# A change to a kernel

A Trainium2 kernel in raw Bass. Each change is traced through the code before it is run; then its result is given, and at the end why.

## The inputs

From the reference program:

~~~python
D_MODEL = 1024
BATCH = 1
SEQ = 2048
DEPTH = 2
DEC_BATCH = 1
DEC_SEQ = 256
PAST_LEN = 128
N_MIXERS = 2
N_ATTN_LAYERS = (DEPTH + 1) // 2
N_FNET_LAYERS = DEPTH // 2
DA_HEADS = 8
DA_HEAD_DIM = D_MODEL // DA_HEADS // 2
DA_V_DIM = 2 * DA_HEAD_DIM
FN_GROUPS = 8
FN_GROUP_DIM = D_MODEL // FN_GROUPS
Q_BLOCK = 128
EPS = 1e-6
SUBLN_EPS = 1e-5
LAMBDA_STD = 0.1
kernel_name = "diffattn_fnet_interleaved_encoder"
_drawn_inputs = setup_inputs
def setup_inputs(seed: int = 0) -> dict:
    key = jax.random.key(seed)
    ks = jax.random.split(key, 16)
    D = D_MODEL
    na, nf = N_ATTN_LAYERS, N_FNET_LAYERS
    nrm = jax.random.normal
    return {
        "x_prompt": nrm(ks[0], (BATCH, SEQ, D), jnp.float32),
        "x_sample": nrm(ks[1], (DEC_BATCH, DEC_SEQ, D), jnp.float32),
        "attn_norm": 1.0 + 0.01 * nrm(ks[2], (na, D), jnp.float32),
        "attn_w_in": nrm(ks[3], (na, D, 4 * D), jnp.float32) * D ** -0.5,
        "attn_lambda_q1": LAMBDA_STD * nrm(ks[4], (na, DA_HEAD_DIM), jnp.float32),
        "attn_lambda_k1": LAMBDA_STD * nrm(ks[5], (na, DA_HEAD_DIM), jnp.float32),
        "attn_lambda_q2": LAMBDA_STD * nrm(ks[6], (na, DA_HEAD_DIM), jnp.float32),
        "attn_lambda_k2": LAMBDA_STD * nrm(ks[7], (na, DA_HEAD_DIM), jnp.float32),
        "attn_subln": 1.0 + 0.01 * nrm(ks[8], (na, DA_V_DIM), jnp.float32),
        "attn_w_out": nrm(ks[9], (na, D, D), jnp.float32) * D ** -0.5,
        "fnet_norm": 1.0 + 0.01 * nrm(ks[10], (nf, D), jnp.float32),
        "fnet_w_in": nrm(ks[11], (nf, D, 2 * D), jnp.float32) * D ** -0.5,
        "fnet_w_out": nrm(ks[12], (nf, D, D), jnp.float32) * D ** -0.5,
        "final_norm": 1.0 + 0.01 * nrm(ks[13], (D,), jnp.float32),
    }
def setup_inputs(seed=0):
    import zlib
    import numpy as np
    out = dict(_drawn_inputs(seed))
    spreads = {}
    factors = {'attn_norm': 5.878,
     'attn_lambda_k1': 3.78,
     'attn_lambda_q2': 3.988,
     'attn_subln': 8.0,
     'fnet_norm': 8.0,
     'final_norm': 5.483}
    for name, (base, spread) in spreads.items():
        noise = np.random.default_rng([zlib.crc32(name.encode()), seed]).standard_normal(out[name].shape)
        drawn = base * np.exp(spread * noise) if base else spread * noise
        out[name] = __import__('jax').numpy.asarray(drawn.astype(out[name].dtype))
    for name, factor in factors.items():
        out[name] = (out[name] * factor).astype(out[name].dtype)
    return out
~~~

## The kernel

This version passes the check below. Parts that the changes do not touch are left out, as marked.

~~~python
import math
from contextlib import ExitStack
import numpy as np
import concourse.bass as bass
from concourse import mybir
F32 = mybir.dt.float32
F32R = mybir.dt.float32r
ALU = mybir.AluOpType
ACT = mybir.ActivationFunctionType
AX_X = mybir.AxisListType.X
P = 128
D = 1024
KB = D // P
S_PROMPT, S_SAMPLE = 2048, 256
T = S_PROMPT + S_SAMPLE
HEADS = 8
HD = 64
GROUP = 512
GROUPS = [(t, min(GROUP, T - t)) for t in range(0, T, GROUP)]
# ... lines 20 to 26 left out
def wait(eng, sem, value):
    if not (isinstance(value, int) and value <= 0):
        eng.wait_ge(sem, value)
def hold(eng, held, sem, value):
    eng.wait_ge(sem, value)
    eng.sem_inc(held, 1)
def f32(ap):
    return ap.bitcast(F32)
class Memory:
    def __init__(self, nc, stack, tag):
        self.nc, self.tag = nc, tag
        self.stack = stack.enter_context(ExitStack())
        self.sems = []
        stack.callback(self.clear)
    def sb(self, name, shape, dt=F32):
        return self.stack.enter_context(self.nc.sbuf_tensor(f"{self.tag}_{name}", shape, dt))
    def ps(self, name, shape, dt=F32):
        return self.stack.enter_context(self.nc.psum_tensor(f"{self.tag}_{name}", shape, dt))
    def sem(self, name):
        self.sems.append(self.nc.alloc_semaphore(f"{self.tag}_{name}"))
        return self.sems[-1]
    def clear(self):
        self.nc.clear_and_free_semaphores(self.sems)
# ... lines 50 to 56 left out
        self.fence = stack.enter_context(nc.sbuf_tensor("arena", [P, ARENA // 4], F32))
# ... lines 58 to 66 left out
def attend_ahead(b, qk_hi, qk_lo, consts):
    S, PAIR = S_PROMPT, 2 * P
    loads = []
    for n in range(2):
        key = qk_hi[HEADS, HD * n:HD * n + HD, 0:S]
        loads += [(b["ka"][0:HD, n], key), (b["ka"][HD:P, n], key)]
    loads.append((b["kb"][0:HD], qk_lo[HEADS, 0:HD, 0:S]))
    loads.append((b["kb"][HD:], consts["position"]))
    hi, lo = (x[0, :, 0:PAIR].rearrange("(n p) t -> p n t", p=HD) for x in (qk_hi, qk_lo))
    loads += [(b["qa"][0:HD], hi), (b["qa"][HD:P], lo), (b["qb"][0:HD], hi)]
    loads += [(b["qb"][HD:, n], consts["penalty"][0, :, 0:PAIR]) for n in range(2)]
    loads += [(b["diag"][:], consts["diag"][0]), (b["ident_r"][:], consts["ident"])]
    return [(f32(dst), src) for dst, src in loads]
# ... lines 80 to 87 left out
def rows_gate_ahead(b, gate):
    return (b["g_in"][:], half_unit(gate, 0))
def whole(ap):
    return ap.rearrange("p a b -> p (a b)")
def rows_branch_ahead(b, branch, n):
    return (b["b_in"][:, n], half_unit(branch, n))
# ... lines 94 to 102 left out
def fourier_ahead(b, w_dram, consts):
    loads = [(b["slices"][:, g].rearrange("p k t -> p (k t)")[:, :D], w_dram[g * P:(g + 1) * P, :]) for g in range(4)]
    return loads + [(b["chan"][:], consts["chan"])]
def alibi_constants():
# ... lines 107 to 114 left out
    return {"ident": np.eye(P, dtype=np.float32),
# ... lines 116 to 118 left out
def three_pass(pe, out, a_hi, a_lo, b_hi, b_lo, ks, first=True, last=True):
    mm = None
    for n, k in enumerate(ks):
        pe.matmul(out, a_hi(k), b_hi(k), start=first and n == 0, stop=False)
# ... lines 123 to 129 stand in the diff
    with ExitStack() as stack:
        m = Memory(nc, stack, tag)
        xh = m.sb("xh", [P, KB, T], F32R)
        xl = m.sb("xl", [P, KB, T], F32R)
        xr = arena.at("ia_xr", 0, [P, ROWS, D])
        h = arena.at("ia_h", 16 * KIB, [P, 2, KB, P])
        squares = arena.at("ia_squares", 24 * KIB, [P, D])
        raw = m.sb("raw", [P, 2, KB, P])
# ... lines 138 to 147 stand in the diff
        acc = m.ps("acc", [P, 8, GROUP])
        consts_in, consts_set = m.sem("consts_in"), m.sem("consts_set")
        x_in = [m.sem(f"x_in{s}") for s in range(ROWS)]
        row_sums, rooted, inverted, scaled = m.sem("row_sums"), m.sem("rooted"), m.sem("inverted"), m.sem("scaled")
        turned, normed, x_hi = m.sem("turned"), m.sem("normed"), m.sem("x_hi")
        x_lo, x_lo_pool = m.sem("x_lo"), m.sem("x_lo_pool")
        raw_in = [m.sem(f"raw_in{u}") for u in range(2)]
# ... lines 155 to 161 stand in the diff
        def lo_of_pool(t):
            return t % 2 == 1 and t > ALONE
# ... lines 164 to 168 left out
        N_SPLIT = NG * sections[0][0]
        def units(eng, between=None):
            for n, (g, u) in enumerate(first_units):
                yield n, u, u, g, n % 2, sections[0][1], sections[0][2], u, 32 * (n // 2)
            blocks0, stores = 0, 0
            for no, (blocks, kind, dest) in enumerate(sections):
                per = 32 if kind == "split" else 16
                done = 2 if no == 0 else 0
                with eng.Fori(0, (blocks - done) // 2) as j:
# ... lines 178 to 190 left out
        with nc.Block() as block:
            @block.sync
            def _(sp):
                loaded, split_stores = 0, []
                def between(no, stores):
                    split_stores.append(stores)
                    if no == 1:
                        for s in range(2):
                            sp.wait_ge(stored[s], split_stores[0])
                        sp.wait_ge(copied, 16 * len(copies))
                        for dst, src in ahead:
                            sp.dma_start(dst, src).then_inc(ahead_in, 16)
                for unit, blk, u, g, s, kind, dest, _, _ in units(sp, between):
                    if isinstance(unit, int) and unit < BEGUN and loaded < NT:
                        upto = min(EARLY + 2 * unit + 4, NT)
                        for t in range(loaded, upto):
                            wait(sp, turned, t - ROWS + 1)
                            sp.dma_start(xr[:, t % ROWS], rows_of(source, t)).then_inc(x_in[t % ROWS], 16)
                            if t == 0:
                                sp.dma_start(ident[:], ident_dram).then_inc(consts_in, 16)
                                sp.dma_start(norm_w[:], norm_dram).then_inc(consts_in, 16)
                        loaded = upto
                        if loaded == NT:
                            for dst, src in copies:
                                sp.dma_start(dst, src).then_inc(copied, 16)
                    t0, n = GROUPS[g]
                    sp.wait_ge(out_hi, unit + 1)
                    sp.dma_start(dest[0][bass.ds(blk, 1), :, t0:t0 + n].rearrange("a p t -> p (a t)"),
                                 stage[:, s, :n]).then_inc(stored[s], 16)
                    if kind == "split":
# ... lines 221 to 228 stand in the diff
                w_view = w_dram.rearrange("a (k p) n -> p (a k) n", p=P)
                def load(b, u):
# ... lines 231 to 274 left out
            def _(pe):
                pe.wait_ge(consts_in, 32)
                def turn(t):
                    pe.wait_ge(scaled, t + 1)
                    wait(pe, normed, t - 1)
# ... lines 280 to 312 left out
            def _(act):
# ... lines 314 to 321 left out
                def token_high(t):
                    act.wait_ge(normed, t + 1)
                    act.activation(xh[:, :, t * P:(t + 1) * P], h[:, t % 2], ACT.Copy).then_inc(x_hi, 1)
                for n, blk, u, g, s, kind, dest, _, slot_stores in units(act):
# ... lines 326 to 333 left out
                    wait(act, stored[s], slot_stores)
# ... lines 335 to 338 left out
            def _(dve):
# ... lines 340 to 346 left out
                def scale_columns(t):
# ... lines 348 to 351 left out
                    dve.tensor_tensor(h[:, t % 2], x_tile(t), norm_w[:, :, None].to_broadcast([P, KB, P]),
                                      ALU.mult).then_inc(normed, 1)
# ... lines 354 to 357 left out
                for n, blk, u, g, s, kind, dest, _, slot_stores in units(dve):
# ... lines 359 to 370 left out
                    wait(dve, stored[s], slot_stores)
                    dve.tensor_tensor(stage[:, 2 + s, :width].bitcast(F32R), acc[:, bank(n, g), :width], stage[:, s, :width],
                                      ALU.subtract).then_inc(out_lo, 1)
def load_lambda(m, sp_sem):
    return dict(vec=m.sb("lam_vec", [P, 4, HD]), prod=m.sb("lam_prod", [P, 2, HD]),
                dot=m.sb("lam_dot", [P, 2]), exps=m.sb("lam_exps", [P, 2]), neg=m.sb("lam_neg", [P, 1]),
                loaded=sp_sem, dotted=m.sem("lam_dotted"), exped=m.sem("lam_exped"), done=m.sem("lam_done"))
def lambda_load(sp, lam, vectors):
    for n, v in enumerate(vectors):
        sp.dma_start(lam["vec"][:, n], v.to_broadcast([P, HD])).then_inc(lam["loaded"], 16)
def lambda_dots(dve, lam):
    dve.wait_ge(lam["loaded"], 64)
    dve.tensor_tensor(lam["prod"][:], lam["vec"][:, 0::2], lam["vec"][:, 1::2], ALU.mult).then_inc(lam["dotted"], 1)
    dve.wait_ge(lam["dotted"], 1)
    dve.tensor_reduce(lam["dot"][:], lam["prod"][:], AX_X, ALU.add).then_inc(lam["dotted"], 1)
def lambda_exps(act, lam):
    act.wait_ge(lam["dotted"], 2)
    act.activation(lam["exps"][:], lam["dot"][:], ACT.Exp).then_inc(lam["exped"], 1)
def lambda_negative(dve, lam):
    dve.wait_ge(lam["exped"], 1)
# ... lines 391 to 397 stand in the diff
    NC = NB // 4
    HALF = 2 * GROUP
# ... lines 400 to 406 left out
    with ExitStack() as stack:
        m = Memory(nc, stack, "pa")
        ka = [first["ka"], m.sb("ka1", [P, 2, S], F32R)]
        kb = [[first["kb"], m.sb("kb01", [HD + ALIBI, S], F32R)],
              [m.sb(f"kb1{n}", [HD + ALIBI, S], F32R) for n in range(2)]]
        qa = [first["qa"], m.sb("qa1", [P, 2, PAIR], F32R)]
        qb = [first["qb"], m.sb("qb1", [HD + ALIBI, 2, PAIR], F32R)]
        diag = [first["diag"], m.sb("diag1", [P, P], F32R)]
        vt = m.sb("vt", [P, T])
        vv = m.sb("vv", [P, NB + 2, P])
        p0 = m.sb("p0", [P, 4, S])
# ... lines 418 to 423 stand in the diff
        kb_s = m.sb("kb_s", [HD + ALIBI, 2, SHORT], F32R)
        qa_s = m.sb("qa_s", [P, 2, SHORT], F32R)
        qb_s = m.sb("qb_s", [HD + ALIBI, 2, SHORT], F32R)
        diag_s = m.sb("diag_s", [P, P], F32R)
# ... lines 428 to 449 stand in the diff
        squared, summed, rooted = m.sem("squared"), m.sem("summed"), m.sem("rooted")
        inverted, normalised, gated = m.sem("inverted"), m.sem("normalised"), m.sem("gated")
# ... lines 452 to 466 left out
        o_copied = m.sem("o_copied")
        o_stored = [m.sem(f"o_stored{n}") for n in range(2)]
# ... lines 469 to 475 stand in the diff
            order += [(t, "v", t - 1)] if 1 <= t <= NC + 1 else []
        UNITS = len(order)
# ... lines 478 to 498 left out
        def step_parts(h, q):
            first, scored = is_first(h), not is_past(h)
# ... lines 501 to 516 left out
        with nc.Block() as block:
            @block.sync
            def _(sp):
# ... lines 520 to 523 left out
                def load_k(h, hs, n):
                    sp.dma_start(f32(ka[hs][0:HD, n]), row(qk_hi, HEADS + h, HD * n, HD, 0, S)).then_inc(k_in[hs][n], 16)
                    sp.dma_start(f32(ka[hs][HD:P, n]), row(qk_hi, HEADS + h, HD * n, HD, 0, S)).then_inc(k_in[hs][n], 16)
                    sp.dma_start(f32(kb[hs][n][0:HD]), row(qk_lo, HEADS + h, HD * n, HD, 0, S)).then_inc(k_in[hs][n], 16)
                def load_q(h, g):
                    s, t0 = g % 2, g * PAIR
                    sp.dma_start(f32(qa[s][0:HD]), maps(qk_hi, h, t0, PAIR)).then_inc(q_in[s], 16)
                    sp.dma_start(f32(qa[s][HD:P]), maps(qk_lo, h, t0, PAIR)).then_inc(q_in[s], 16)
                    sp.dma_start(f32(qb[s][0:HD]), maps(qk_hi, h, t0, PAIR)).then_inc(q_in[s], 16)
                    for n in range(2):
                        sp.dma_start(f32(qb[s][HD:, n]), row(consts["penalty"], h, 0, ALIBI, t0, PAIR)).then_inc(q_in[s], 16)
                    sp.dma_start(f32(diag[s][:]), row(consts["diag"], h, 0, P, 0, P)).then_inc(q_in[s], 16)
                def load_sample(h):
# ... lines 537 to 540 left out
                    for n in range(2):
                        sp.dma_start(f32(qb_s[HD:, n]), row(consts["penalty"], h, 0, ALIBI, 0, SHORT)).then_inc(sample_in, 16)
                    sp.dma_start(f32(diag_s[:]), row(consts["diag"], h, 0, P, 0, P)).then_inc(sample_in, 16)
                def load_v(h):
                    sp.dma_start(vt[:], row(v_dram, h, 0, P, 0, T)).then_inc(v_in, 16)
                sp.dma_start(f32(kb[0][1][0:HD]), row(qk_lo, HEADS, HD, HD, 0, S)).then_inc(k_in[0][1], 16)
                sp.dma_start(f32(kb[0][1][HD:]), consts["position"]).then_inc(k_in[0][1], 16)
                load_q(0, 1)
                sp.dma_start(ident[:], consts["ident"]).then_inc(consts_in, 16)
                load_v(0)
                for n in range(2):
                    sp.dma_start(f32(kb[1][n][HD:]), consts["position"]).then_inc(consts_in, 16)
                    sp.dma_start(f32(kb_s[HD:, n]), consts["position"][:, 0:SHORT]).then_inc(consts_in, 16)
                def step(h, hs, q):
# ... lines 555 to 560 left out
                    if parts["out"]:
                        g, back = OUT_AT[q]
                        hold(sp, sp_held, o_copied, OUTS * (h - back) + g + 1)
                        if g < NP:
                            sp.dma_start(row(o_dram, h - back, 0, P, g * PAIR, PAIR), o_out[:, g % 2]).then_inc(o_stored[g % 2], 16)
                        else:
                            sp.dma_start(row(o_dram, h - back, 0, P, T0, SHORT), o_out_s[:]).then_inc(short_stored, 16)
# ... lines 568 to 577 left out
                        load_sample(h)
                    if is_first(h) and 8 <= q < 8 + len(copies):
# ... lines 580 to 585 stand in the diff
                            sp.dma_start(dst, src).then_inc(unit_in, 16)
                        sp.dma_start(row_w[:], subln).then_inc(unit_in, 16)
                        for dst, src in ahead:
                            sp.dma_start(dst, src).then_inc(ahead_in, 16)
                    if is_last(h) and q == NB - 1:
                        sp.wait_ge(scores, SCORES * (HEADS - 1) + 4 * (NB - 2))
                        sp.dma_start(ahead_gate[0], ahead_gate[1]).then_inc(gate_in, 16)
# ... lines 593 to 596 left out
                sp.wait_ge(copied, 16 * len(copies))
                sp.wait_ge(ahead_in, 16 * len(ahead))
# ... lines 599 to 719 left out
            def _(act):
# ... lines 721 to 735 left out
                def exponential(h, q, j):
# ... lines 737 to 745 left out
                    act.activation(dst[:, half * HALF:(half + 1) * HALF],
                                   score[:, (4 * q + j) % RING].rearrange("p a b -> p (a b)"), ACT.Exp,
                                   bias=neg_max[:, q % 2, n:n + 1], scale=SCALE,
                                   accum_out=half_sum[:, q % 2, n, half:half + 1]).then_inc(exps, 1)
# ... lines 750 to 798 left out
            def _(dve):
# ... lines 800 to 807 left out
                def negative(h, q, n):
                    dve.wait_ge(halves_max, SCORES * h + 4 * q + 2 * n + 2)
                    dve.tensor_scalar(neg_max[:, q % 2, n:n + 1], half_max[:, q % 2, n, 0:1],
                                      half_max[:, q % 2, n, 1:2], -SCALE, ALU.max, ALU.mult).then_inc(maxima, 1)
# ... lines 812 to 817 left out
                def inverse_sums(h, q):
# ... lines 819 to 827 left out
                    dve.reciprocal(inv_sum[:, par], row_sum[:, par]).then_inc(inverses, 1)
# ... lines 829 to 858 left out
                dve.memset(ones[:], 1.0).then_inc(tail_set, 1)
# ... lines 860 to 863 left out
                for n in range(2):
                    dve.wait_ge(rooted, n + 1)
                    for c in range(2):
                        dve.reciprocal(sq[:, n, c], sq[:, n, c]).then_inc(inverted, 1)
# ... lines 868 to 900 left out
def project_rows(nc, tag, w_dram, branch, gate, residual, out, ident_dram=None, subln=None, columns=None, column_norm=None, final_norm=None, first=None, branches=1, ahead=(), columns_last=None, branch_last=None):
    HALF_H = KB // 2
    N_UNITS = 2 * N_PAIRS
    SLOTS = 4
    rms = subln is not None
    NORMED = 2 if rms else 0
    with ExitStack() as stack:
# ... lines 908 to 920 left out
        if rms:
            ones = m.sb("ones", [P, P])
            sq = m.sb("sq", [P, 2, 2, GROUP])
# ... lines 924 to 927 left out
        if columns is not None:
            ident = m.sb("ident", [P, P])
# ... lines 930 to 960 left out
        stored = [m.sem(f"stored{s}") for s in range(SLOTS)]
# ... lines 962 to 979 left out
        with nc.Block() as block:
            @block.sync
            def _(sp):
# ... lines 983 to 1054 left out
                for s in range(SLOTS):
                    sp.wait_ge(stored[s], 16 * ((NT + SLOTS - 1 - s) // SLOTS))
                wait(sp, ahead_in, 16 * len(ahead))
            @block.gpsimd
            def _(pool):
# ... lines 1060 to 1073 left out
                def split_squares(n):
                    pool.wait_ge(squared, n + 1 - NORMED)
                    pool.wait_ge(summed, n - NORMED)
                    pool.tensor_copy(sq_h[:], sq[:, n % 2]).then_inc(sq_hi, 1)
                    pool.wait_ge(sq_hi, n - SPLIT + 1)
                    pool.tensor_tensor(sq_l[:], sq[:, n % 2], f32(sq_h[:]), ALU.subtract).then_inc(sq_lo, 1)
# ... lines 1080 to 1090 left out
            def _(pe):
# ... lines 1092 to 1104 left out
                def multiply(t, half, heads=range(KB)):
                    s, at, cols = (t // 2) % 2, slice((t % 2) * P, (t % 2) * P + P), slice(half * GROUP, (half + 1) * GROUP)
                    mm = three_pass(pe, acc[:, t % 2, half], lambda k: ah[:, s, k, at], lambda k: al[:, s, k, at],
                                    lambda k: wh[:, k, cols], lambda k: wl[:, k, cols], heads,
                                    first=heads[0] == 0, last=heads[-1] == KB - 1)
# ... lines 1110 to 1135 left out
                for p in range(2, N_PAIRS + 1):
                    t = 2 * p - 2
                    ahead = rms and 2 * p + 3 < N_UNITS
# ... lines 1139 to 1158 left out
            def _(act):
# ... lines 1160 to 1218 left out
                for p in range(2, N_PAIRS + 1):
                    t = 2 * p - 2
                    ahead = rms and 2 * p + 3 < N_UNITS
# ... lines 1222 to 1240 left out
            def _(dve):
# ... lines 1242 to 1244 left out
                if rms:
                    dve.memset(ones[:], 1.0).then_inc(consts_set, 1)
                    dve.wait_ge(consts_set, 3)
                    dve.tensor_copy(ones_r[:], ones[:]).then_inc(consts_set, 1)
# ... lines 1249 to 1259 left out
                def add(t, half):
# ... lines 1261 to 1263 left out
                    rows = x1[:, t % SLOTS, half * GROUP:(half + 1) * GROUP]
                    dve.tensor_tensor(rows, acc[:, t % 2, half], rows, ALU.add).then_inc(added, 1)
# ... lines 1266 to 1268 left out
                def scale_out(t):
                    dve.wait_ge(row_inv, t + 1)
                    if t >= 2:
                        dve.wait_ge(stored[(t - 2) % SLOTS], 16 * ((t - 2) // SLOTS + 1))
# ... lines 1273 to 1310 left out
                for p in range(2, N_PAIRS + 1):
                    t = 2 * p - 2
                    late = rms and 2 * p + 1 < N_UNITS
                    ahead = rms and 2 * p + 3 < N_UNITS
# ... lines 1315 to 1329 left out
                    if ahead:
                        head_inverse(2 * p + 2, 1)
                    row_inverse(t)
                    if ahead:
# ... lines 1334 to 1342 left out
                    scale_out(NT - 1)
                else:
# ... lines 1345 to 1351 stand in the diff
        wh = m.sb("wh", [P, KB, D], F32R)
        wl = m.sb("wl", [P, KB, D], F32R)
        raw = first["raw"]
        h_in = [first["h_in"], m.sb("h_in1", [P, KB, GATE_T])]
        xh = m.sb("xh", [P, 2, KB, GATE_T], F32R)
        xl = m.sb("xl", [P, 2, KB, GATE_T], F32R)
        stage = m.sb("stage", [P, STAGES, GATE_T])
        acc = m.ps("acc", [P, KB, GROUP])
        raw_in = [m.sem(f"raw_in{s}") for s in range(RAW)]
        m.sems.append(h_last)
        ahead_in, zeroed = m.sem("ahead_in"), m.sem("zeroed")
        group_in = [m.sem(f"group_in{s}") for s in range(2)]
        w_hi, w_lo = m.sem("w_hi"), m.sem("w_lo")
# ... lines 1365 to 1371 stand in the diff
        def halves_in(g, u):
            return h_in[g % 2][:, HALF_K * u:HALF_K * u + HALF_K]
        with nc.Block() as block:
            @block.sync
            def _(sp):
                def load_group(g):
                    wait(sp, half_lo, 2 * (g - 2))
                    if g == N_GATE - 1:
                        sp.wait_ge(h_last, 16)
                    sp.dma_start(h_in[g % 2][:], h_dram[:, :, g * GATE_T:(g + 1) * GATE_T].rearrange("k p t -> p k t")).then_inc(
                        group_in[g % 2], 16)
                for k in range(RAW, KB):
                    wait(sp, w_lo, k - RAW + 1)
                    sp.dma_start(raw[:, k % RAW], w_dram[k * P:(k + 1) * P, :]).then_inc(raw_in[k % RAW], 16)
# ... lines 1386 to 1388 left out
                for g in range(N_GATE):
                    for b in range(KB):
                        unit = KB * g + b
                        sp.wait_ge(taken, unit + 1)
                        sp.dma_start(dest[b, :, g * GATE_T:(g + 1) * GATE_T], stage[:, unit % STAGES]).then_inc(
                            stored[unit % STAGES], 16)
                        if b == HALF_K and g + 3 < N_GATE:
                            load_group(g + 3)
                        if g == N_GATE - 1 and b == 0:
                            sp.wait_ge(w_lo, KB)
# ... lines 1399 to 1406 stand in the diff
                for k in range(KB):
                    pool.wait_ge(slab_hi, k + 1)
                    pool.tensor_tensor(xl[:, 0, k], h_in[0][:, k], f32(xh[:, 0, k]), ALU.subtract).then_inc(slab_lo, 1)
                for g in range(1, N_GATE):
# ... lines 1411 to 1415 left out
            def _(pe):
                def multiply(g, b, ks):
                    s, cols = g % 2, slice(b * P, (b + 1) * P)
                    mm = three_pass(pe, acc[:, b, :GATE_T], lambda k: wh[:, k, cols], lambda k: wl[:, k, cols],
                                    lambda k: xh[:, s, k], lambda k: xl[:, s, k], ks, first=ks[0] == 0, last=ks[-1] == KB - 1)
# ... lines 1421 to 1436 left out
            def _(act):
# ... lines 1438 to 1441 left out
                def gate(unit):
                    act.wait_ge(products, unit + 1)
                    wait(act, stored[unit % STAGES], 16 * (unit // STAGES))
                    act.activation(stage[:, unit % STAGES], acc[:, unit % KB, :GATE_T], ACT.Silu).then_inc(taken, 1)
# ... lines 1446 to 1479 left out
    S, H = S_PROMPT, S_PROMPT // 4
# ... lines 1481 to 1495 left out
    S = S_SAMPLE
# ... lines 1497 to 1499 left out
    return {k: np.ascontiguousarray(v) for k, v in out.items()}
PAIRS = HEADS // 2
# ... lines 1502 to 1508 stand in the diff
    with ExitStack() as stack:
        m = Memory(nc, stack, "fl")
# ... lines 1511 to 1523 stand in the diff
        middle_r = m.sb("middle_r", [P, 2, KB], F32R)
        short_nyq = m.sb("short_nyq", [P, S_SAMPLE])
        ends = m.sb("ends", [P, 2 * PAIRS])
        mix = m.sb("mix", [P, 4, KB, P])
        g_more = m.sb("g_more", [P, S])
# ... lines 1529 to 1534 stand in the diff
        sample_in = [m.sem(f"sample_in{s}") for s in range(2)]
        mixed, folded, middles = m.sem("mixed"), m.sem("folded"), m.sem("middles")
# ... lines 1537 to 1547 left out
        a_short = spare[:, :4 * (COS + SIN)].rearrange("p (a b c) -> p a b c", a=2, b=2)
        short = spare[:, 4 * (COS + SIN):4 * (COS + SIN) + 8 * S_SAMPLE].rearrange("p (a n b k) -> p a n b k", a=2, n=2, b=2)
# ... lines 1550 to 1561 left out
        units = [("short", part, s) for s in range(2) for part in ("cos", "sin")]
# ... lines 1563 to 1575 left out
        def wait_banks(eng, unit):
            n = unit_no[unit]
            if n < RING:
                eng.wait_ge(w_lo, 3 * N_PREP)
                return
            before = units[n - RING]
            if before[0] in ("short", "tile", "middle"):
                eng.wait_ge(out_lo, rows_units.index(before) + 1)
            elif before[0] == "nyquist":
                eng.wait_ge(nyq_copied, 4)
            elif before[0] == "even":
                eng.wait_ge(x_copied, before[1] + 1)
            else:
                eng.wait_ge(f_done, 4 * before[1] + 4)
        def wait_ring(eng, user):
# ... lines 1591 to 1594 left out
            if before[0] == "short":
                eng.wait_ge(products, unit_no[("short", "sin", before[1])] + 1)
            else:
                eng.wait_ge(products, unit_no[before] + 1)
# ... lines 1599 to 1610 left out
        with nc.Block() as block:
            @block.sync
            def _(sp):
                def load_raw(g):
                    if g >= 4:
                        sp.wait_ge(prepared, g - 3)
                    sp.dma_start(slices[:, g % 4].rearrange("p k t -> p (k t)")[:, :D],
                                 w_dram[g * P:(g + 1) * P, :]).then_inc(raw_in[g % 4], 16)
                def tokens(slot, t0, n, arrived):
                    sp.dma_start(slices[:, slot, :, 0:n], h_dram[:, :, t0:t0 + n].rearrange("k p t -> p k t")).then_inc(arrived, 16)
                sp.dma_start(f32(extra[0:1]), consts["extra"][0:1, :]).then_inc(ends_in, 16)
                sp.dma_start(f32(nyq[:]), consts["nyquist"]).then_inc(ends_in, 16)
                for g in range(4, N_PREP):
                    load_raw(g)
                for part in range(2):
                    sp.dma_start(f32(short[:, part]),
                                 consts["short"][part].rearrange("n (b p) k -> p n b k", p=P)).then_inc(short_in, 16)
# ... lines 1628 to 1650 left out
                for e in range(2):
                    rows = slice(HD * e + 1, HD * e + HD)
                    sp.dma_start(by_sign[1, rows, :, S:T], short_rows[rows, :, 1]).then_inc(short_stored, 16)
# ... lines 1654 to 1657 left out
                for n in range(TB + 1, 2 * TB):
                    load_fold(n)
                    if n == TB + 2:
                        sp.wait_ge(products, unit_no[("middle",)] + 1)
                        for part in range(2):
                            for kind in range(2):
                                sp.dma_start(f32(time_table(part, kind)),
                                             consts["time"][part, kind].rearrange("(b p) k -> p b k", p=P)).then_inc(tables_in, 16)
                sp.wait_ge(products, unit_no[("tile",) + sin_tiles[-1]] + 1)
                for part in range(2):
                    for kind in range(2, 4):
# ... lines 1669 to 1674 stand in the diff
                sp.wait_ge(nyq_copied, 5)
                for e in range(2):
                    sp.dma_start(by_group[1, 0, :, e, 0:S], nyq_rows[e::2]).then_inc(nyq_stored, 16)
                for q in range(PAIRS):
                    sp.wait_ge(f_done, 4 * q + 4)
                    sp.wait_ge(f_ends, 2 * q + 1)
                    sp.dma_start(f_dram[2 * q, :, 0:S], low_tile(q)).then_inc(low_stored[q % 2] if q < PAIRS - 1 else f_last, 16)
                    sp.wait_ge(f_turned, 3 * q + 3)
                    sp.wait_ge(f_ends, 2 * q + 2)
                    for e in range(2):
                        rows = slice(HD * e + 1, HD * e + HD)
                        sp.dma_start(f_dram[2 * q + 1, rows, 0:S], high_tile(q)[rows]).then_inc(
                            high_stored[q % 2] if q < PAIRS - 1 else f_last, 16)
                    if q == PAIRS - 2:
# ... lines 1689 to 1692 left out
                        sp.dma_start(ahead_branch[0], ahead_branch[1]).then_inc(unit_in, 16)
# ... lines 1694 to 1698 left out
                sp.wait_ge(ahead_in, 16 * len(ahead))
            @block.tensor
            def _(pe):
# ... lines 1702 to 1761 left out
                def end_sum(q):
                    rows = slice(0, P) if q < PAIRS else slice(0, HEADS)
# ... lines 1764 to 1769 left out
                def even_transform(q):
                    unit = ("even", q) if q < PAIRS else ("nyquist",)
                    rows = slice(0, P) if q < PAIRS else slice(0, HEADS)
# ... lines 1773 to 1823 left out
            def _(act):
# ... lines 1825 to 1845 left out
                def rows(unit):
                    act.wait_ge(products, unit_no[unit] + 1)
                    out = banks(unit)
                    if unit[0] == "short":
                        s = unit[2]
                        if unit[1] == "cos":
                            dst, src = a_short[:, 0, s, :COS].rearrange("p (h c) -> p h c", h=2), out[:, :, :COS_HALF]
                        else:
                            dst, src = a_short[:, 0, s, COS:], out[:, 0]
                    elif unit[0] == "middle":
                        dst, src = ac[0:1, 0, 2 * TB].rearrange("p (h c) -> p h c", h=2), out[0:1, :, :COS_HALF]
                    elif unit[1] < 2:
                        dst, src = ac[:, 0, 2 * unit[2] + unit[1]].rearrange("p (h c) -> p h c", h=2), out[:, :, :COS_HALF]
# ... lines 1859 to 1862 left out
                def short_cos(q):
                    act.wait_ge(short_done, q + 1)
# ... lines 1865 to 1870 stand in the diff
                high(0, 0)
                rows(("short", "cos", 0))
                rows(("short", "sin", 0))
                high(1, 0)
                rows(("short", "cos", 1))
                rows(("short", "sin", 1))
                for j in range(1, TB):
                    high(0, j)
                    rows(("tile", 0, j - 1))
                    high(1, j)
                    rows(("tile", 1, j - 1))
# ... lines 1882 to 1929 left out
            def _(dve):
# ... lines 1931 to 1965 left out
                def fold_tiles(n):
                    phase, j = fold_order[n]
                    cos = phase == "cos"
                    near, far, first, second = (mix[:, x] for x in range(4))
# ... lines 1970 to 1973 left out
                    dve.tensor_tensor(first, near, far, own).then_inc(folded, 1)
# ... lines 1975 to 1981 left out
                def take(unit):
# ... lines 1983 to 1993 left out
                    elif unit[0] == "middle":
                        hi, lo = (ac[0:1, x, 2 * TB].rearrange("p (h c) -> p h c", h=2) for x in range(2))
                        src = out[0:1, :, :COS_HALF]
                    elif unit[1] < 2:
                        hi, lo = (ac[:, x, 2 * unit[2] + unit[1]].rearrange("p (h c) -> p h c", h=2) for x in range(2))
# ... lines 1999 to 2003 left out
                def short_pair(q):
# ... lines 2005 to 2007 left out
                    dve.tensor_tensor(high, low, sines, ALU.subtract).then_inc(short_taken, 1)
                    dve.wait_ge(short_taken, 2 * q + 1)
# ... lines 2010 to 2015 stand in the diff
                take(("short", "cos", 1))
                take(("short", "sin", 1))
                for j in range(1, TB):
                    fold(j)
                    if j == TB - 1:
# ... lines 2021 to 2061 left out
            def _(pool):
# ... lines 2063 to 2073 left out
                pool.tensor_tensor(whole(rows["g_in"][:]), whole(rows["b_in"][:, 0]), whole(rows["g_in"][:]), ALU.mult).then_inc(unit_gated, 1)
# ... lines 2075 to 2078 left out
def encoder(nc, x_prompt, x_sample, attn_norm, attn_w_in, lq1, lk1, lq2, lk2, attn_subln, attn_w_out,
            fnet_norm, fnet_w_u, fnet_w_gate, fnet_w_out, final_norm, const_in, y_prompt, y_sample):
    def scratch(name, shape):
        return nc.dram_tensor(name, shape, F32, kind="Internal").ap()
    consts = {k: scratch(f"const_{k}", list(v.shape)) for k, v in const_in.items()}
    by_block = [KB, P, T]
    qk_hi, qk_lo = scratch("qk_hi", [2 * HEADS, P, T]), scratch("qk_lo", [2 * HEADS, P, T])
    v, attn_gate, o = scratch("v", by_block), scratch("attn_gate", by_block), scratch("o", by_block)
    x1, normed = scratch("x1", [T, D]), scratch("normed", by_block)
    fnet_gate, f = scratch("fnet_gate", by_block), scratch("f", by_block)
    lam = (lq1, lk1, lq2, lk2)
    attention_tables = ("ident", "position", "penalty", "diag")
# ... lines 2091 to 2112 stand in the diff
    import concourse.bacc as bacc
    from concourse.bass_utils import run_bass_kernel_spmd
    nc = bacc.Bacc("TRN2", target_bir_lowering=False, num_devices=1)
# ... lines 2116 to 2125 left out
    w_in, order = np.asarray(inputs["fnet_w_in"])[0], fourier_order()
    a["fnet_w_u"] = feed("fnet_w_u", w_in[:, :D].T)
    a["fnet_w_gate"] = feed("fnet_w_gate", w_in[:, D:][:, order])
    a["fnet_w_out"] = feed("fnet_w_out", np.asarray(inputs["fnet_w_out"])[:, order])
    const_in = {k: feed(f"table_{k}", v) for k, v in {**alibi_constants(), **fourier_constants()}.items()}
# ... lines 2131 to 2139 left out
~~~

## The check

Each version is built for the chip and then run in the instruction-level simulator with its race detector on. The run must end, and the outputs must be finite and agree with the reference within bounds. A version can fail by a data race, a semaphore race, a deadlock, NaN or inf, wrong values, a read of memory that it has not written, or a refusal by the build. The simulator fills memory that was never written with NaN and refuses most reads of bytes that still belong to an earlier tile.

## Change 1, to the kernel above

~~~diff
--- before.py
+++ after.py
@@ -123,7 +123,7 @@
         pe.matmul(out, a_hi(k), b_lo(k), start=False, stop=False)
         mm = pe.matmul(out, a_lo(k), b_hi(k), start=False, stop=last and n == len(ks) - 1)
     return mm
-def project_resident(nc, tag, w_dram, norm_dram, ident_dram, sections, source, copies, arena, ahead):
+def project_resident(nc, tag, w_dram, norm_dram, ident_dram, sections, source, copies, arena, ahead, stored):
     ROWS = 4
     EARLY = 8
     ALONE = 6
@@ -138,10 +138,10 @@
         wh = m.sb("wh", [P, 2, KB, P], F32R)
         wl = m.sb("wl", [P, 2, KB, P], F32R)
         stage = m.sb("stage", [P, 4, GROUP])
-        ident = m.sb("ident", [P, P])
         norm_w = m.sb("norm_w", [P, KB])
         eps = m.sb("eps", [P, 1])
         one = m.sb("one", [P, 1])
+        ident = m.sb("ident", [P, P])
         square_sum = m.sb("square_sum", [P, ROWS])
         root = m.sb("root", [P, ROWS])
         rstd = m.sb("rstd", [P, ROWS])
@@ -155,7 +155,6 @@
         w_hi, w_lo = m.sem("w_hi"), m.sem("w_lo")
         products = m.sem("products")
         out_hi, out_lo = m.sem("out_hi"), m.sem("out_lo")
-        stored = [m.sem(f"stored{s}") for s in range(2)]
         copied, pool_held = m.sem("copied"), m.sem("pool_held")
         ahead_in = m.sem("ahead_in")
         all_blocks = sum(n for n, _, _ in sections)
@@ -221,8 +220,6 @@
                         sp.wait_ge(out_lo, unit + 1)
                         sp.dma_start(dest[1][bass.ds(blk, 1), :, t0:t0 + n].rearrange("a p t -> p (a t)"),
                                      stage[:, 2 + s, :n]).then_inc(stored[s], 16)
-                for s in range(2):
-                    sp.wait_ge(stored[s], units.stores)
                 sp.wait_ge(ahead_in, 16 * len(ahead))
             @block.gpsimd
             def _(pool):
@@ -391,7 +388,7 @@
     dve.tensor_tensor(lam["neg"][:], lam["exps"][:, 1:2], lam["exps"][:, 0:1], ALU.subtract).then_inc(lam["done"], 1)
     dve.wait_ge(lam["done"], 1)
     dve.tensor_scalar(lam["neg"][:], lam["neg"][:], LAM_INIT, None, ALU.subtract).then_inc(lam["done"], 1)
-def attend(nc, qk_hi, qk_lo, v_dram, o_dram, consts, lam_vectors, copies, first, rows, subln, ahead, ahead_branch, ahead_gate):
+def attend(nc, qk_hi, qk_lo, v_dram, o_dram, consts, lam_vectors, copies, first, rows, subln, ahead, ahead_branch, ahead_gate, gate_stored, gate_stores):
     S, NB = S_PROMPT, S_PROMPT // P
     PAIR = 2 * P
     NP = NB // 2
@@ -418,6 +415,11 @@
         p1 = m.sb("p1", [P, 2, S])
         wt = m.sb("wt", [P, 2, NB, PAIR])
         o_out = m.sb("o_out", [P, 2, PAIR])
+        half_max = m.sb("half_max", [P, 2, 2, 2])
+        neg_max = m.sb("neg_max", [P, 2, 2])
+        half_sum = m.sb("half_sum", [P, 2, 2, 2])
+        row_sum = m.sb("row_sum", [P, 2, 2])
+        inv_sum = m.sb("inv_sum", [P, 2, 2])
         ident = m.sb("ident", [P, P])
         ident_r = first["ident_r"]
         ka_s = m.sb("ka_s", [P, 2, SHORT], F32R)
@@ -428,22 +430,19 @@
         p_s = m.sb("p_s", [P, 2, 2, SHORT])
         wt_s = m.sb("wt_s", [P, 2, SHORT])
         o_out_s = m.sb("o_out_s", [P, SHORT])
-        ones = m.sb("ones", [P, P])
-        sq = m.sb("sq", [P, 2, 2, GROUP])
-        half_max = m.sb("half_max", [P, 2, 2, 2])
-        neg_max = m.sb("neg_max", [P, 2, 2])
-        half_sum = m.sb("half_sum", [P, 2, 2, 2])
-        row_sum = m.sb("row_sum", [P, 2, 2])
-        inv_sum = m.sb("inv_sum", [P, 2, 2])
         max_s = m.sb("max_s", [P, 2, 2])
         neg_s = m.sb("neg_s", [P, 2, 2])
         sum_s = m.sb("sum_s", [P, 2, 2])
         inv_s = m.sb("inv_s", [P, 2, 2])
+        ones = m.sb("ones", [P, P])
         row_w = m.sb("row_w", [P, 1])
         eps = m.sb("eps", [P, 1])
+        lam = load_lambda(m, m.sem("lam_in"))
+        sq = m.sb("sq", [P, 2, 2, GROUP])
         score = m.ps("score", [P, RING, 2, GROUP])
         turned = m.ps("turned", [P, GROUP])
         o_acc = m.ps("o_acc", [P, PAIR])
+        m.sems += gate_stored
         consts_in = m.sem("consts_in")
         ahead_in, unit_in, gate_in = m.sem("ahead_in"), m.sem("unit_in"), m.sem("gate_in")
         tail_set, row_set = m.sem("tail_set"), m.sem("row_set")
@@ -469,7 +468,6 @@
         short_stored = m.sem("short_stored")
         copied = m.sem("copied")
         pool_held, sp_held = m.sem("pool_held"), m.sem("sp_held")
-        lam = load_lambda(m, m.sem("lam_in"))
         order = []
         for t in range(STEPS):
             order += [(t, "w", c) for c in range(1 if t == 1 else NC)]
@@ -580,6 +578,8 @@
                         hold(sp, sp_held, scores, SCORES * h + 4 * q)
                         sp.dma_start(copies[q - 8][0], copies[q - 8][1]).then_inc(copied, 16)
                     if is_last(h) and q == 9:
+                        for stored in gate_stored:
+                            sp.wait_ge(stored, gate_stores)
                         sp.wait_ge(scores, SCORES * (HEADS - 1))
                         sp.wait_ge(o_stored[0], 16 * (NP // 2 * (HEADS - 1) + 1))
                         for dst, src in ahead_branch:
@@ -1345,7 +1345,7 @@
                     take_turned(NT - 1)
 GATE_T = 3 * P
 N_GATE = T // GATE_T
-def project_gate(nc, tag, w_dram, h_dram, dest, first, ahead, h_last):
+def project_gate(nc, tag, w_dram, h_dram, dest, first, ahead, h_last, stored):
     RAW, STAGES = 3, 4
     with ExitStack() as stack:
         m = Memory(nc, stack, tag)
@@ -1365,7 +1365,6 @@
         slab_hi, slab_lo = m.sem("slab_hi"), m.sem("slab_lo")
         half_hi, half_lo = m.sem("half_hi"), m.sem("half_lo")
         products, taken = m.sem("products"), m.sem("taken")
-        stored = [m.sem(f"stored{s}") for s in range(STAGES)]
         HALF_K = KB // 2
         def halves(buffer, g, u):
             return buffer[:, g % 2, HALF_K * u:HALF_K * u + HALF_K]
@@ -1399,8 +1398,6 @@
                             sp.wait_ge(half_lo, 2 * (N_GATE - 2))
                             for dst, src in ahead:
                                 sp.dma_start(dst, src).then_inc(ahead_in, 16)
-                for s in range(STAGES):
-                    sp.wait_ge(stored[s], 16 * KB * N_GATE // STAGES)
                 sp.wait_ge(ahead_in, 16 * len(ahead))
             @block.gpsimd
             def _(pool):
@@ -1502,7 +1499,7 @@
 COS_HALF = 2 * P + PAIRS
 COS = 2 * COS_HALF
 SIN = HEADS * HD
-def fourier_layer(nc, h_dram, w_dram, f_dram, consts, first, rows, ahead, ahead_gate, ahead_branch, f_last):
+def fourier_layer(nc, h_dram, w_dram, f_dram, consts, first, rows, ahead, ahead_gate, ahead_branch, f_last, gate_stored):
     S, H, TB = S_PROMPT, S_PROMPT // 4, S_PROMPT // 4 // P
     RING = 3
     N_PREP = HEADS
@@ -1511,13 +1508,13 @@
         wc = m.sb("wc", [P, 2, KB, COS], F32R)
         ws = m.sb("ws", [P, 2, KB, SIN], F32R)
         asn = m.sb("asn", [P, 2, 2 * TB, SIN], F32R)
+        ac = m.sb("ac", [P, 2, 2 * TB + 1, COS], F32R)
         slices, chan = first["slices"], first["chan"]
         ring_at = (nc.sbuf_base + 31) // 32 * 32
         ring01 = m.sb("ring01", [P, 2, 2, KB, P], F32R)
         ring = [ring01[:, 0], ring01[:, 1], first["ring"][:]]
         low_even, high_even = (nc.alloc_sbuf_tensor_at(f"fl_rows{n}", [P, S], F32, offset=ring_at + 4 * S * n)
                                for n in range(2))
-        ac = m.sb("ac", [P, 2, 2 * TB + 1, COS], F32R)
         extra = m.sb("extra", [P, H], F32R)
         nyq = m.sb("nyq", [P, TB + 1, 2], F32R)
         middle = m.sb("middle", [P, 2, KB])
@@ -1529,6 +1526,10 @@
         ps = m.ps("ps", [P, 8, GROUP])
         ahead_in, unit_in, unit_gated, ends_in, tables_in, short_in = m.sem("ahead_in"), m.sem("unit_in"), m.sem("unit_gated"), m.sem("ends_in"), m.sem("tables_in"), m.sem("short_in")
         raw_in = [m.sem(f"raw_in{s}") for s in range(4)]
+        m.sems += gate_stored
+        def gate_kept(eng):
+            for stored in gate_stored:
+                eng.wait_ge(stored, 16 * KB * N_GATE // len(gate_stored))
         prepared = m.sem("prepared")
         w_hi, w_lo = m.sem("w_hi"), m.sem("w_lo")
         slice_in = m.sem("slice_in")
@@ -1669,6 +1670,7 @@
                         sp.dma_start(f32(time_table(part, kind)),
                                      consts["time"][part, kind].rearrange("(b p) k -> p b k", p=P)).then_inc(tables_in, 16)
                 sp.wait_ge(mixed, mixed_by[-1])
+                gate_kept(sp)
                 sp.dma_start(ahead_gate[0], ahead_gate[1]).then_inc(unit_in, 16)
                 for dst, src in ahead:
                     sp.dma_start(dst, src).then_inc(ahead_in, 16)
@@ -1865,6 +1867,7 @@
                     act.activation(short_rows[:, q, 0], ps[:, 6 + q % 2, 0:S_SAMPLE], ACT.Copy).then_inc(evens, 1)
                 for g in range(N_PREP - 1):
                     weights(g)
+                gate_kept(act)
                 short_high(0)
                 weights(N_PREP - 1)
                 short_high(1)
@@ -2010,6 +2013,7 @@
                     dve.tensor_tensor(low, low, sines, ALU.add).then_inc(short_taken, 1)
                 for g in range(N_PREP):
                     weights(g)
+                gate_kept(dve)
                 fold(0)
                 take(("short", "cos", 0))
                 take(("short", "sin", 0))
@@ -2091,22 +2095,24 @@
     with ExitStack() as stack:
         arena = Arena(nc, stack)
         pa, oa, fg, fl, of = attend_first(arena), rows_first(arena, "oa"), gate_first(arena), fourier_first(arena), rows_first(arena, "of")
+        in_stored = [nc.alloc_semaphore(f"in_stored{n}") for n in range(2)]
+        out_stored = [nc.alloc_semaphore(f"out_stored{n}") for n in range(4)]
         columns_last, rows_last = nc.alloc_semaphore("columns_last"), nc.alloc_semaphore("rows_last")
         project_resident(nc, "ia", attn_w_in, attn_norm, const_in["ident"],
                          [(2 * HEADS, "split", (qk_hi, qk_lo)), (HEADS, "plain", (v,)), (HEADS, "silu", (attn_gate,))],
                          (x_prompt[0], x_sample[0]),
-                         [(consts[k], const_in[k]) for k in attention_tables], arena, attend_ahead(pa, qk_hi, qk_lo, consts))
+                         [(consts[k], const_in[k]) for k in attention_tables], arena, attend_ahead(pa, qk_hi, qk_lo, consts), in_stored)
         attend(nc, qk_hi, qk_lo, v, o, consts, lam,
                [(consts[k], const_in[k]) for k in const_in if k not in attention_tables],
                pa, oa, attn_subln, rows_weights_ahead(oa, attn_w_out), [rows_branch_ahead(oa, o, n) for n in range(2)],
-               rows_gate_ahead(oa, attn_gate))
+               rows_gate_ahead(oa, attn_gate), in_stored, 16 * (2 * 2 * HEADS + 2 * HEADS) * len(GROUPS) // 2)
         project_rows(nc, "oa", attn_w_out, o, attn_gate, lambda t: rows_of((x_prompt[0], x_sample[0]), t),
                      lambda t: x1[t * P:(t + 1) * P, :], ident_dram=const_in["ident"], subln=attn_subln, columns=normed,
                      column_norm=fnet_norm, first=oa, branches=2, ahead=gate_ahead(fg, fnet_w_gate, normed),
                      columns_last=columns_last)
-        project_gate(nc, "fg", fnet_w_gate, normed, fnet_gate, fg, fourier_ahead(fl, fnet_w_u, consts), columns_last)
+        project_gate(nc, "fg", fnet_w_gate, normed, fnet_gate, fg, fourier_ahead(fl, fnet_w_u, consts), columns_last, out_stored)
         fourier_layer(nc, normed, fnet_w_u, f, consts, fl, of, rows_weights_ahead(of, fnet_w_out), rows_gate_ahead(of, fnet_gate),
-                      rows_branch_ahead(of, f, 0), rows_last)
+                      rows_branch_ahead(of, f, 0), rows_last, out_stored)
         project_rows(nc, "of", fnet_w_out, f, fnet_gate, lambda t: x1[t * P:(t + 1) * P, :],
                      lambda t: rows_of((y_prompt[0], y_sample[0]), t), final_norm=final_norm, first=of, branch_last=rows_last)
 def kernel(**inputs):
~~~

### Trace

1. The diff, hunk by hunk.
 - `project_resident` takes `stored` as a parameter. Its own two semaphores and its final `sp.wait_ge(stored[s], units.stores)` go. `ident` moves behind `one`.
 - `attend` takes `gate_stored, gate_stores`. The five small statistics buffers move up. `ones`, `row_w`, `eps`, `lam` come next, and `sq` is now last. `m.sems += gate_stored`, and SP gets a wait at the last head's `q == 9`.
 - `project_gate` takes `stored`, and its final waits go.
 - `fourier_layer` puts `ac` before `ring01` and adds `gate_kept` on SP, ACT and DVE. The semaphores join its `m.sems`.
 - `encoder` allocates `in_stored` (2) and `out_stored` (4) and passes them on.

2. Which stores can outlive `project_resident`? Writers of a slot run `wait(act, stored[s], slot_stores)` or the DVE twin before reusing it, so each reuse needs all earlier stores of that slot. The first trip (unit 0) waits for 0. A split unit adds 32 per slot and a plain one 16. After the last unit, at most the last store of each slot is open, and both are from the "silu" section, so they target `attn_gate`. Each such store reads `stage[:, s]`.

3. Can `load_v(0)` at the start of `attend` read `v` before it is complete? The v section is followed by 8 gate blocks × 5 groups = 40 units, 20 per slot. The first gate unit of each slot waits for a count that includes the last v store of that slot. SP then waits on `out_hi`, so the order reaches SP too. The Trainium skill's DMA page warns that queue order is no completion order and that a shared semaphore with two DMAs in flight misleads at intermediate counts. Here the waits ask for the full total of all stores issued on the slot, so no later one can fill in. `qk_hi` and `qk_lo` are older still and also covered by `split_stores[0]` before the ahead loads.

4. Which bytes of `attend` lie on `stage`? Offsets are from the common start after the arena. In `ia`: `xh` 73,728, `xl` 73,728, `raw`, `wh`, `wl` 8,192 each, so `stage` is 172,032 to 180,224. The move of `ident` is behind it and shifts only `norm_w`, `eps` and `one`.
 In `attend`: `ka1` 16,384; three `kb` 24,576; `qa1` and `qb1` 4,096; `diag1` 512; `vt` and `vv` 18,432; `p0` 32,768; `p1` 16,384; `wt` 32,768; `o_out` 2,048, giving 147,968. The five statistics at 32 each give 148,128. `ident` 512, then `ka_s`, `kb_s`, `qa_s`, `qb_s` 8,192 (with SHORT = 256), `diag_s` 512, `p_s` 4,096, `wt_s` 2,048 and `o_out_s` 1,024 give 164,512. Four small ones give 164,640, `ones` 165,152, `row_w` and `eps` 165,216, `lam` (1,024 + 512 + 96) 166,848. `sq` is 166,848 to 175,040.
 Only `sq` meets `stage`, with 5,184 bytes of slack in front of it. `lam`, filled by DMA near the start, would be the danger and is below.

5. Is `sq` first written after the stores are known complete? SP waits both `gate_stored` before it issues `ahead_branch` with `unit_in`. `sq` holds squares of the branch unit in `rows["b_in"]`, which those DMAs fill, so a writer needs `unit_in`, which SP raises only after the wait. The lines that first write `sq` are left out; printed DVE lines only take its reciprocal, in place, after `rooted`. The data dependency carries the order. `ahead_gate`, the read of `attn_gate`, is at `q == NB - 1`, later on the same SP stream.

6. Does 16 * (2*2*8 + 2*8) * 5 // 2 match? 48 stores per group × 5 groups = 240, 120 per slot, 1,920. By the slots: 160 units alternate, 80 per slot; 40 split units give 80 stores and 40 others 40. The total is 120 × 16 = 1,920. The count is reached exactly, so no hang, and no increment remains when `attend` clears them at exit. `ia`'s own clear no longer touches these semaphores while stores are open.

7. `project_gate`: ACT waits `16 * (unit // STAGES)` before a slot's reuse, so four stores at most remain, to `fnet_gate`. Count: 8 × 6 = 48 units, 12 per slot, 192. `gate_kept` asks 16 * 8 * 6 // 4 = 192. It matches.

8. Where is `fg`'s `stage`? `wh` and `wl` 65,536, `h_in1` 12,288 gives 77,824, `xh` and `xl` 49,152 gives 126,976. `stage` is 126,976 to 133,120.
 In `fl`: `wc` 2 × 8 × 520 × 4 = 33,280; `ws` to 66,048; `asn` to 98,816; `ac` 2 × 9 × 520 × 4 = 37,440 to 136,256. `ring01` starts at 136,256, clear of the stage. In the old order it would have covered 98,816 to 131,584 and been hit by early writes. Only `ac[:, 1, 4..7]` now overlaps.

9. Who writes `ac` early? `take` on DVE writes both lo rows, and `rows` on ACT the hi rows. `gate_kept(dve)` stands before `fold(0)` and the first `take`, and `gate_kept(act)` before any `rows`. The weight passes in front of them serve the prepared matrices.
 What of the alias `spare`, whose definition is left out, since SP loads `short` into it before `gate_kept(sp)`? `a_short` takes 4 × 1,032 floats and `short` 2,048 more, 24,704 bytes. If it is `ac` from its start, `short` ends at 123,520, 3,456 bytes below the stage; in `asn` or `wc` it is lower. `short_rows`, written by ACT after `short_done`, follows `gate_kept(act)` in any case. `extra` and `nyq` sit after `ring01`.

10. Does `ring_at` still name `ring01`? It is read from `nc.sbuf_base` immediately before `ring01`, and two rows of 8,192 bytes fit in its 32,768. The alias moves with it.

11. DRAM: `rows_gate_ahead(of, fnet_gate)` is issued on SP directly after `gate_kept(sp)`. The clears of `out_stored` come at `fl`'s exit, after all three engines waited for the final value. Six more semaphores are held longer, which is small against the 256 on the core, of which some are reserved. The sizes of the reordered buffers are unchanged, so no SBUF growth.

12. Weighing: the riskiest new access is the write of `sq` over the first 3,008 bytes of the old `stage`, closed by `sp.wait_ge(stored, gate_stores)` in front of the `unit_in` DMAs. Next is `ac`'s lo part over `fg`'s stage, closed by `gate_kept(dve)`. Counts match the increments and every read of the late-stored DRAM follows a wait. What remains uncertain is an unprinted early writer of `sq` or of `ac` through `spare`. The forecast is a pass.

Verdict before the run: it passes the check (chance of passing: 87 in 100).

### Result

The version passed the check.

## Why change 1 passed

A near version failed with a data race:

~~~text
RaceCondition: Single-core race (core 0)
WRITE(pa_lam_vec) without proper synchronization with prior op READ(ia_stage) that updates in_stored0 to 1920, but this WRITE only waited on in_stored0 >= 1904. Both are SDMA packets (numbered per (queue, engine) ring, over the whole run, in the order their producers registered them): prior is packets on HWDGE queue of SP (qSPDynamicHW) engines 0,1,2,3,4,5,6,7,8,9,10,11,12,13,14,15 (#275 on engine 0); current is packets on SWDGE queue 0 (qPoolDynamic) engines 0,1,2,3,4,5,6,7,8,9,10,11,12,13,14,15 (#32 on engine 0): different DMA queues, and nothing but a waited semaphore orders packets across  [cut]
[cut]
~~~

From that version to this one:

~~~diff
--- before.py
+++ after.py
@@ -436,7 +436,8 @@
         inv_s = m.sb("inv_s", [P, 2, 2])
         ones = m.sb("ones", [P, P])
-        sq = m.sb("sq", [P, 2, 2, GROUP])
         row_w = m.sb("row_w", [P, 1])
         eps = m.sb("eps", [P, 1])
+        lam = load_lambda(m, m.sem("lam_in"))
+        sq = m.sb("sq", [P, 2, 2, GROUP])
         score = m.ps("score", [P, RING, 2, GROUP])
         turned = m.ps("turned", [P, GROUP])
@@ -468,5 +469,4 @@
         copied = m.sem("copied")
         pool_held, sp_held = m.sem("pool_held"), m.sem("sp_held")
-        lam = load_lambda(m, m.sem("lam_in"))
         order = []
         for t in range(STEPS):
~~~

The risk is that the last `ia` store of each slot is still reading `stage` when `attend` starts, because `sp.wait_ge(stored[s], units.stores)` is gone. Counted from the shared start after the arena, `stage` spans 172,032 to 180,224, assuming small buffers padded to 32 bytes.

The near version allocated `lam` after `sq`, `row_w` and `eps`. `lam_vec` then sat at 173,408 to 174,432, and stage slot 0 ends at 174,080, so the two overlap. Its message names that pair: `WRITE(pa_lam_vec)` against `READ(ia_stage)`. The write had waited only to 1904, which is 1920 less the 16 of the last store. The queues differ (SWDGE and HWDGE).

Here `lam` comes before `sq` and ends at 166,848, which is 5,184 bytes below `stage`, so the early load has nothing to race with. `sq` alone overlaps, by 3,008 bytes. SP waits `gate_stores` = 1,920, the exact total, before it issues the branch DMAs on `unit_in`. That this precedes the first `sq` write is likely; the lines of that first write are left out.

The rule comes from the message ("nothing but a waited semaphore orders packets across") and from the DMA page: only the full count means that the data has landed. In the fourier layer `gate_kept` waits 192 ahead of `take` and `rows`.

On a chip. No chip run of this version is shown, and a pass in the simulator leaves that open.

The trace in hindsight. The forecast was right. Step 4 decided it: `lam` ends below `stage` and only `sq` overlaps. Step 6's 1,920 agrees with the near version's message.

Step 8 is false: "it would have covered 98,816 to 131,584 and been hit". `ring01` is 2 × 2 × 8 × 128 × 4 = 16,384 bytes, so in the old order it ended at 115,200, below the gate stage at 126,976; `ac` would have covered the stage instead. Step 10 is false: "fit in its 32,768"; the two rows fill its 16,384 exactly.

Step 5 rested on unprinted writers of `sq`, and step 9 on the unprinted `spare`. The pass shows the simulator found no race in either place.

To carry over. When a phase's closing wait on its stores is moved into the next phase, add up both layouts in bytes and check that every buffer lying on the old staging area is first written after the full-count wait, DMA loads issued at the start above all.
